# A change to a kernel

A Trainium2 kernel in Tile. Each change is traced through the code before it is run; then its result is given, and at the end why.

## The inputs

From the reference program:

~~~python
D_MODEL = 1024
BATCH = 1
SEQ = 256
DEPTH = 2
HEAD_DIM = 64
DSA_HEADS = 4
DSA_TOPK = 256
IDX_HEADS = 8
IDX_DIM = 32
FOX_HEADS = 6
NSA_HEADS = 6
NSA_KV_GROUPS = 2
NSA_HPG = NSA_HEADS // NSA_KV_GROUPS
NSA_CMP_LEN = 32
NSA_CMP_STRIDE = 16
NSA_SEL_BLOCK = 64
NSA_SEL_N = 16
NSA_WINDOW = 512
NSA_Q_BLOCK = 64
Q_BLOCK = 128
ROPE_THETA = 10000.0
LN_EPS = 1e-5
ALPHA = (2.0 * DEPTH) ** 0.25
BETA = (8.0 * DEPTH) ** -0.25
DSA_W = DSA_HEADS * HEAD_DIM
FOX_W = FOX_HEADS * HEAD_DIM
NSA_W = NSA_HEADS * HEAD_DIM
NSA_KV_W = NSA_KV_GROUPS * HEAD_DIM
MIX_W = DSA_W + FOX_W + NSA_W
IN_WIDTH = sum(w for _, w in IN_SPLITS)
kernel_name = "hybrid_dsa_fox_nsa_parallel_heads"
_drawn_inputs = setup_inputs
def setup_inputs(seed: int = 0) -> dict:
    key = jax.random.key(seed)
    ks = jax.random.split(key, 12)
    D = D_MODEL
    L = NSA_CMP_LEN
    nrm = lambda k, shape, s: jax.random.normal(k, shape, jnp.float32) * s
    return {
        "x": nrm(ks[0], (BATCH, SEQ, D), 1.0),
        "c": nrm(ks[1], (BATCH, D), 1.0),
        "w_ada": nrm(ks[2], (DEPTH, D, 3 * D), 0.1 * D ** -0.5),
        "b_ada": nrm(ks[3], (DEPTH, 3 * D), 0.01),
        "w_in": nrm(ks[4], (DEPTH, D, IN_WIDTH), D ** -0.5),
        "b_f": jax.random.uniform(ks[5], (DEPTH, FOX_HEADS), jnp.float32, 1.0, 4.0),
        "cmp_pe": nrm(ks[6], (DEPTH, 2, L, HEAD_DIM), 0.1),
        "cmp_w1": nrm(ks[7], (DEPTH, 2, L * HEAD_DIM, HEAD_DIM), (L * HEAD_DIM) ** -0.5),
        "cmp_w2": nrm(ks[8], (DEPTH, 2, HEAD_DIM, HEAD_DIM), HEAD_DIM ** -0.5),
        "w_out": nrm(ks[9], (DEPTH, MIX_W, D), BETA * MIX_W ** -0.5),
        "ln_g": 1.0 + nrm(ks[10], (DEPTH, D), 0.01),
        "ln_b": nrm(ks[11], (DEPTH, D), 0.01),
    }
def setup_inputs(seed=0):
    import zlib
    import numpy as np
    out = dict(_drawn_inputs(seed))
    spreads = {}
    factors = {'b_ada': 8.0, 'b_f': 2.689, 'cmp_pe': 8.0, 'ln_g': 4.035, 'ln_b': 3.914}
    for name, (base, spread) in spreads.items():
        noise = np.random.default_rng([zlib.crc32(name.encode()), seed]).standard_normal(out[name].shape)
        drawn = base * np.exp(spread * noise) if base else spread * noise
        out[name] = __import__('jax').numpy.asarray(drawn.astype(out[name].dtype))
    for name, factor in factors.items():
        out[name] = (out[name] * factor).astype(out[name].dtype)
    return out
~~~

## The kernel

This version passes the check below. Parts that the changes do not touch are left out, as marked.

~~~python
import math
from contextlib import ExitStack
import numpy as np
import concourse.bass as bass
import concourse.tile as tile
from concourse import mybir
from concourse._compat import with_exitstack
F32 = mybir.dt.float32
F32R = mybir.dt.float32r
BF16 = mybir.dt.bfloat16
ALU = mybir.AluOpType
AF = mybir.ActivationFunctionType
AX = mybir.AxisListType
PSUM = bass.MemoryType.PSUM
P = 128
S = 256
D = 1024
NK = D // P
DEPTH = 2
HD = 64
NC_CMP = 15
TOPK = 64
ALPHA = (2.0 * DEPTH) ** 0.25
EPS = 1e-5
NEG = -1.0e30
FILL = -3.0e38
TAKEN = -3.4e38
SPLITS = (
# ... lines 29 to 35 left out
COL = {}
# ... lines 37 to 40 left out
IN_WIDTH = _o
NSA_HEAD_ORDER = (0, 3, 1, 4, 2, 5)
NSA_PERM = np.concatenate([np.arange(h * HD, (h + 1) * HD) for h in NSA_HEAD_ORDER])
MIX_PERM = np.concatenate([np.arange(256), 640 + NSA_PERM, np.arange(256, 640)])
VCOLS = np.concatenate([COL[n] for n in ("dsa_v", "nsa_vs", "nsa_vw", "fox_v")])
CHUNKS = {
# ... lines 47 to 51 left out
TILES = [COL["nsa_kc"], COL["nsa_vc"]]
# ... lines 53 to 55 left out
GATE_TILES = [COL["gate"][MIX_PERM][i * P:(i + 1) * P] for i in range(8)]
FIRST = [("AB", "CD")] * 7 + [("AB", "C", "D")]
def stream_plan():
    plan, off = {}, 0
    def put(key, n):
        nonlocal off
        plan[key] = (off, n)
        off += n
# ... lines 64 to 82 left out
PLAN, TOT = stream_plan()
def build_stream(w_ada, w_in, w_out, cmp_w1, cmp_w2):
    out = np.empty((P, TOT), w_in.dtype)
    def put(key, a):
        off, n = PLAN[key]
        out[:, off:off + n] = a.reshape(P, n)
# ... lines 89 to 111 left out
def rope_tables(dim):
    half = dim // 2
    inv = (np.float32(10000.0) ** (-np.arange(half, dtype=np.float32) / np.float32(half))).astype(np.float32)
    ang = np.arange(S, dtype=np.float32)[:, None] * inv[None, :]
    c, s = np.cos(ang), np.sin(ang)
    cf = np.concatenate([c, c], 1).reshape(2, P, dim).transpose(1, 0, 2)
    sf = np.concatenate([-s, s], 1).reshape(2, P, dim).transpose(1, 0, 2)
    return np.ascontiguousarray(cf, np.float32), np.ascontiguousarray(sf, np.float32)
# ... lines 120 to 130 left out
    fill = np.where(causal < 0, FILL, 0.0).astype(np.float32)
# ... lines 132 to 150 left out
def bcast(ap, axis, n):
    return ap.unsqueeze(axis).to_broadcast([*ap.shape[:axis], n, *ap.shape[axis:]])
def stream_order():
    o = []
    def chunk(c, l):
        o.extend((c, l, q) for q in range(4))
    def ada(l, j):
        o.extend(("ada", l, j, h) for h in range(2))
    def adag(l, j):
        o.extend(("ada", l, 2 * j + i, 2) for i in range(2))
    def tiles(l, i):
        o.append(("T", l, i))
# ... lines 163 to 191 left out
        for _, keys in extra:
# ... lines 193 to 196 left out
class Order:
    LAT = dict(P=0.22, A=0.14, V=0.13, G=0.16)
    def __init__(self, caps):
        self.free_at = {e: 0.0 for e in "PAVG"}
        self.caps = dict(caps)
        self.slots = {k: [0.0] * n for k, n in caps.items()}
        self.ev = {}
        self.tasks = []
        self.seq = 0
        self.now = 0.0
        self.room = {}
        self.used = {}
    def spawn(self, gen, prio):
        self.seq += 1
        t = dict(gen=gen, prio=prio, seq=self.seq, ready=self.now, req=None)
        self.tasks.append(t)
        self._next(t)
    def _next(self, t):
        try:
            t["req"] = next(t["gen"])
        except StopIteration:
            self.tasks.remove(t)
    def set(self, *name):
        self.ev[name] = self.now
    def release(self, tag, n=1):
        cls = None
        if isinstance(tag, tuple):
            tag, cls = tag
            self.used[tag, cls] -= n
        self.slots[tag].extend([self.now] * n)
# ... lines 227 to 259 left out
    def _key(t):
        p = t["prio"]
        return (p() if callable(p) else p, t["seq"])
    def run(self):
        while True:
# ... lines 265 to 284 left out
            self._next(t)
def pr(name, l):
    return PR.get(f"{name}{l}", PR.get(name))
def fmm(*cols):
    return sum(max(c, 128) for c in cols) / 600.0
def rmm(cols, n=1):
    return n * cols / 2400.0
def cact(n, ptr=0):
    return 0.08 + 0.00087 * n + 0.093 * ptr
def cvec(n, k=1):
    return k * (0.08 + 0.00107 * n)
def cfast(n, k=1):
    return k * (0.08 + 0.00055 * n)
def cpool(n):
    return 0.1 + 0.0022 * n
RW = [6, 5]
PR = dict(zn='VV', upart=4, ul='VVVV', nrm='AAAA', cord='ABDC', t1q=0, cuts=(0, 512, 1024), oq=(0, 1, 2, 3), tord=(0, 1, 2, 3, 4, 5, 6, 7, 8, 9, 10, 11, 12, 13, 14, 15), gpp=(0, 1), res=-3.5, warm=10, tol=0.1, ada_at=(12, 0.25), adag_at=((0, 0.5), (11, 1)), ow=(512, 256), aff=0, tw=512, nact=((0, 0), (1, 0), (0, 1), (1, 1)), pro='', gp0=(0, 1), gp1=(0, 1), acc=4, s=2, pt=1, o=3, ms=3, side=8, topk=3, idx=2, dec=0.5, cmp=1.2, nsa=1.6, dsa=1.7, fox=1.8, gate=4, gate1=6, ada=6, main=10, ev=0, split=4, nahead=2, acc1=1.5, cmp1=3, dec0=1.45, nsa1=1.6, topk1=6, nsa0=1.3, dec1=0.5, idx1=0.3, tord1=(2, 3, 4, 5, 6, 7, 0, 1, 8, 9, 10, 11, 12, 13, 14, 15), dsa0=1.4, oq0=(1, 0, 2, 3), cmp0=1.2, fox1=1.5, dsa1=1.7, fox0=1.1, oq1=(1, 2, 3, 0), topk0=3, tord0=(0, 1, 2, 3, 4, 5, 6, 7, 8, 9, 10, 11, 12, 13, 14, 15), idx0=2, nrm1='AAAA', nrm0='AAAA', t1q0=0, t1q1=0)
@with_exitstack
def trunk(ctx: ExitStack, tc: tile.TileContext, xT, x, crow, wst, bcol, lncol, lnrow, bf_b, pe_b,
          cst, cstb, selm, out, offs):
    nc = tc.nc
    RAW, WH = RW
    V, A, T, G = nc.vector, nc.scalar, nc.tensor, nc.gpsimd
    con = ctx.enter_context(tc.tile_pool(name="con", bufs=1))
    wp = ctx.enter_context(tc.tile_pool(name="wp", bufs=1))
    act = ctx.enter_context(tc.tile_pool(name="act", bufs=1))
    sm = ctx.enter_context(tc.tile_pool(name="sm", bufs=1))
    pp = ctx.enter_context(tc.tile_pool(name="pp", bufs=1, space=PSUM))
    ctx.enter_context(tc.manual_schedule())
    SB = {"chunk": 3, "roped": 2, "osb": 6, "sg": 4, "p": 4, "pT": 4, "t2k": 3, "iacc": 2, "u": 2}
    CAP = {"abc": 8, "acc": PR["acc"], "s": PR["s"], "pt": PR["pt"], "o": PR["o"], "ms": PR["ms"], "ad": 1}
    od = Order({"b": 8, "wh": WH, **SB})
    uid = [0]
    def nm(s):
        uid[0] += 1
        return f"{s}_{uid[0]}"
    def bank(cls, n=1):
        return ("R", "b", n, cls, CAP[cls])
    def unbank(cls, n=1):
        od.release(("b", cls), n)
    def lock(tag, n=1):
        return ("R", tag, n, None, 0)
    def until(*names):
        return ("U", names)
    def ps(*shape):
        n = int(np.prod(shape))
        t = pp.tile([P, 512], F32, tag="b", name=nm("b"), bufs=8)
        v = t[:, :n]
        if len(shape) == 2:
            v = v.rearrange("p (a b) -> p a b", b=shape[1])
        elif len(shape) == 3:
            v = v.rearrange("p (a b c) -> p a b c", b=shape[1], c=shape[2])
        return v
    def buf(tag, *shape):
        return act.tile([P, *shape], F32, tag=tag, name=nm(tag), bufs=SB[tag])
    def small(shape, name, bufs=2, dt=F32, pool=None):
        return (pool or sm).tile(shape, dt, tag=name, name=nm(name), bufs=bufs)
    c_row = act.tile([P, D], F32, tag="row", name="c_row", bufs=1)
    c_sb = c_row[0:1, :]
    cbc = con.tile([P, D], F32, name="cbc")
    A.dma_start(cbc[:, 512:], crow[:, 512:].to_broadcast([P, 512]))
    nc.sync.dma_start(c_sb, crow)
    ones = act.tile([P, S], F32, tag="f1", name="ones", bufs=1)[0:1, 0:P]
    V.memset(ones, 1.0)
    hot = act.tile([P, 512], BF16, tag="f0", name="hot", bufs=1)
    V.memset(hot, 0.0)
    bcol_sb = con.tile([P, DEPTH, 8, 3], F32, name="bcol_sb")
    A.dma_start(bcol_sb, bcol)
    ident_f = con.tile([P, P], F32, name="ident_f")
    A.dma_start(ident_f, selm)
    cf = con.tile([P, cst.shape[1]], F32, name="cf")
    cb = con.tile([P, cstb.shape[1]], BF16, name="cb")
    xT_sb = act.tile([P, 8, S], F32, tag="mH", name="xT_sb")
    x_sb = act.tile([P, 2, D], F32, tag="x", name="x_sb")
    lncol_sb = con.tile([P, DEPTH, 2, 8], F32, name="lncol_sb")
    G.dma_start(lncol_sb, lncol)
    bf_sb = con.tile([P, DEPTH, 6], F32, name="bf_sb")
    G.dma_start(bf_sb, bf_b.to_broadcast([P, DEPTH, 6]))
    w2_sb = con.tile([P, DEPTH, HD], F32, name="w2_sb")
    pe_sb = con.tile([P, DEPTH, 2, 16], F32, name="pe_sb")
# ... lines 365 to 367 left out
    fixed = {("rope",): (cf[:, :nt], cst[:, :nt]), ("masks",): (cf[:, nt:], cst[:, nt:]), ("cb",): (cb, cstb),
             ("x",): (x_sb, x), ("pe",): (pe_sb, pe_b)}
    for l, (o, n) in enumerate(w2):
        fixed["w2", l] = (w2_sb[:, l, :], wst[:, o:o + n])
    for j in range(8):
        fixed["xt", j] = (xT_sb[:, j, :], xT[:, j, :])
    def cv(name):
        o, shp = offs[name]
        n = int(np.prod(shp))
        v = cf[:, o:o + n]
        if len(shp) == 2:
            v = v.rearrange("p (a b) -> p a b", b=shp[1])
        elif len(shp) == 3:
            v = v.rearrange("p (a b c) -> p a b c", b=shp[1], c=shp[2])
        return v
    cos64, sin64, cos32, sin32 = cv("c64"), cv("s64"), cv("c32"), cv("s32")
    tri, causal, fill, cmask = (cv(k) for k in ("tri", "causal", "fill", "cm"))
    ident = ident_f
    ident_b = cb[:, 0:P]
    diag_b = cb[:, P:2 * P]
    esel_b = cb[0:96, 2 * P:2 * P + 6 * P].rearrange("p (h q) -> p h q", q=P)
    mods = [con.tile([P, 8, 3], F32, name=f"mod{l}") for l in range(DEPTH)]
# ... lines 390 to 394 left out
    def load_more():
        while nload[0] < len(order):
            key = order[nload[0]]
            if key in fixed:
                nc.sync.dma_start(*fixed[key])
                dma[0] += 0.5
                nload[0] += 1
                od.ev["raw", key] = dma[0]
                continue
            if live[0] == RAW:
                return
            o, n = PLAN[key]
            t = wp.tile([P, 1024], F32, tag="raw", name=nm("raw"), bufs=RAW)
# ... lines 408 to 411 left out
            dma[0] = max(dma[0] + n * P * 4 / 0.355e6, issue + 2.2 + n * P * 4 / 0.355e6)
            od.ev["raw", key] = dma[0]
            nload[0] += 1
            live[0] += 1
    def raw_done(n=1):
        live[0] -= n
        slot_at.extend([od.now] * n)
        load_more()
# ... lines 420 to 422 left out
    def split_prio():
        return lambda: (-1 if nsplit[0] - consumed[0] < PR["nahead"] else PR["split"])
    def lo_prio(i):
        return lambda: (-1 if i - consumed[0] < PR["nahead"] else PR["split"])
    def split_hi():
        for key in splits:
            yield until(("raw", key))
            yield lock("wh")
            n = loaded[key].shape[1]
            yield ("A", cact(n))
            h = wp.tile([P, 1024], F32R, tag="wh", name=nm("wh"), bufs=WH)
            A.copy(h[:, :n], loaded[key])
# ... lines 435 to 440 left out
    def split_lo(key, on_pool):
        yield until(("wh", key))
        n = loaded[key].shape[1]
        yield ("G", cpool(n)) if on_pool else ("V", cvec(n) - 0.04)
        raw = loaded.pop(key)
        h = ready[key]
        lo = wp.tile([P, 1024], F32R, tag="wl", name=nm("wl"), bufs=WH)
# ... lines 448 to 455 left out
    def piece(key, n):
        return tuple(v.rearrange("p (k n) -> p k n", n=n) for v in ready[key])
    def piece_done(key):
        del ready[key]
        consumed[0] += 1
        od.release("wh")
    def mm3(o, ah, al, bh, bl, start, stop):
        T.matmul(o, ah, bh, start=start, stop=False)
        T.matmul(o, ah, bl, start=False, stop=False)
        T.matmul(o, al, bh, start=False, stop=stop)
    def spread_c():
        od.ev["crow"] = 2.4
        yield until("crow")
        yield bank("ad")
        yield ("P", 2 * fmm(512))
        pc = ps(512)
        T.matmul(pc, ones, c_sb[:, 0:512], start=True, stop=True)
        yield ("A", cact(512))
        A.copy(cbc[:, 0:512], pc)
        unbank("ad")
        od.set("c")
        yield bank("ad")
        yield ("P", PR["warm"] * 512 / 1200)
        pw = ps(512)
        for i in range(PR["warm"]):
            T.matmul(pw, hot[:, 0:P], hot, start=True, stop=True)
        unbank("ad")
    def ada_gemv(l, j, h):
        key = ("ada", l, j, h)
        yield until(("raw", key), ("c",))
        yield ("V", 1.14)
        w = loaded.pop(key)
        V.scalar_tensor_tensor(w, w, 1.0, cbc, op0=ALU.mult, op1=ALU.mult, accum_out=mods[l][:, j, h:h + 1])
        raw_done()
    def ada_first():
        for j in range(8):
            for h in range(2):
                yield from ada_gemv(0, j, h)
            if j == 0:
                yield ("V", 0.15)
                for i in (0, 2):
                    V.tensor_scalar(bcol_sb[:, :, :, i], bcol_sb[:, :, :, i], 1.0, None, op0=ALU.add)
            yield ("V", 0.1)
            m = mods[0][:, j, 0:2]
            V.tensor_tensor(m, m, bcol_sb[:, 0, j, 0:2], op=ALU.add)
            od.set("mod", 0, j)
    def ada_second():
        for j in range(8):
            for h in range(2):
                yield from ada_gemv(1, j, h)
        yield ("V", 0.6)
        m, ln = mods[1], lncol_sb[:, 0]
        V.tensor_tensor(m[:, :, 0:2], m[:, :, 0:2], bcol_sb[:, 1, :, 0:2], op=ALU.add)
        tmp = small([P, 8], "modt", 1)
        V.tensor_tensor(tmp, ln[:, 1, :], m[:, :, 0], op=ALU.mult)
        V.tensor_tensor(m[:, :, 1], m[:, :, 1], tmp, op=ALU.add)
        V.tensor_tensor(m[:, :, 0], m[:, :, 0], ln[:, 0, :], op=ALU.mult)
        od.set("fold")
    Gr = {}
    def gate_task(l):
# ... lines 516 to 518 left out
        m = mods[l][:, :, 2]
        V.tensor_tensor(m, m, bcol_sb[:, l, :, 2], op=ALU.add)
        Gr[l] = small([P, D], "row", 1, pool=act)
        for n in range(2):
            yield bank("ad")
            yield ("P", 4 * fmm(128))
            rows = ps(4, P)
            for i in range(4):
                T.matmul(rows[:, i, :], mods[l][:, 4 * n + i, 2:3].to_broadcast([P, P]), ident_f, start=True,
                         stop=True)
            yield ("A", cact(512))
            A.copy(Gr[l][:, 512 * n:512 * n + 512], rows.rearrange("p a b -> p (a b)"))
            unbank("ad")
            od.set("grow", l, n)
    def rope(dst, src, nh, dim, t, E=None):
        E = E or V
        cosf, sinf = (cos64, sin64) if dim == 64 else (cos32, sin32)
        hf = dim // 2
        x3 = src.rearrange("p (h d) -> p h d", d=dim)
        d3 = dst.rearrange("p (h d) -> p h d", d=dim)
        tmp = small([P, 384], "ropeg" if E is G else "ropet", 1)
        t3 = tmp[:, :nh * dim].rearrange("p (h d) -> p h d", d=dim)
        E.tensor_tensor(d3, x3, bcast(cosf[:, t, :], 1, nh), op=ALU.mult)
        E.tensor_tensor(t3[:, :, :hf], x3[:, :, hf:], bcast(sinf[:, t, :hf], 1, nh), op=ALU.mult)
        E.tensor_tensor(t3[:, :, hf:], x3[:, :, :hf], bcast(sinf[:, t, hf:], 1, nh), op=ALU.mult)
        E.tensor_tensor(dst, dst, tmp[:, :nh * dim], op=ALU.add)
    def qk_tile(tag):
        return act.tile([P, S], F32, tag=tag, name=nm(tag), bufs=1)
    def to_cols(dst_list, t):
        n = len(dst_list)
        yield bank("pt")
        yield ("P", 0.11 * n)
        pt = ps(n, P)
        for i, (dst, lhs, scale) in enumerate(dst_list):
            T.transpose(pt[:, i, :], lhs, ident)
        yield ("A", n * cact(P))
        for i, (dst, lhs, scale) in enumerate(dst_list):
            d = dst[:, t * P:(t + 1) * P]
            if scale is None:
                A.copy(d, pt[:, i, :])
            else:
                A.mul(d, pt[:, i, :], scale)
        unbank("pt")
    def stats_finish(st, gate=None):
        r = small([P, *st.shape[1:]], f"rinv{len(st.shape)}", 6)
        V.tensor_scalar(r, st, 1e-30, None, op0=ALU.max)
        V.reciprocal(r, r)
        if gate is not None:
            V.tensor_tensor(r, r, gate, op=ALU.mult)
        return r
    def head_exp(so, a, nmx, st, ev, box):
        yield lock("p")
        yield ("V", cvec(128) + cvec(256) - 0.04)
        for t in range(2):
            V.tensor_reduce(nmx[:, t, a:a + 1], so[:, P * t:P * t + P * (t + 1)], axis=AX.X, op=ALU.max, negate=True)
        yield ("A", cact(128, 2) + cact(256, 2) - 0.07)
        p_sb = buf("p", 384)
        for t in range(2):
            A.activation(p_sb[:, P * t:P * t + P * (t + 1)], so[:, P * t:P * t + P * (t + 1)], AF.Exp,
                         bias=nmx[:, t, a:a + 1], accum_out=st[:, t, a:a + 1])
        unbank("s")
        box.append(p_sb)
        od.set(*ev)
    def head_pt(l, p_sb, r, a, ev, out_):
        for t in range(2):
            n = P * (t + 1)
            blk = p_sb[:, P * t:P * t + n]
            eng = pr("nrm", l)[2 * a + t]
            yield (eng, {"A": cact(n, 1), "V": 0.06 + cfast(n), "G": cpool(n)}[eng])
            if eng == "A":
                A.mul(blk, blk, r[:, t, a:a + 1])
            elif eng == "V":
                V.tensor_scalar(blk, blk, r[:, t, a:a + 1], None, op0=ALU.mult)
            else:
                G.tensor_tensor(blk, blk, r[:, t, a:a + 1].to_broadcast([P, n]), op=ALU.mult)
        yield bank("pt")
        yield lock("pT")
        yield ("P", 0.33)
        pt = ps(3, P)
        for i in range(3):
            T.transpose(pt[:, i, :], p_sb[:, P * i:P * i + P], ident)
        od.release("p")
        yield ("A", cact(384) - 0.04)
        pT = buf("pT", 384)
        A.copy(pT, pt.rearrange("p a b -> p (a b)"))
        unbank("pt")
        out_.append(pT)
        od.set(*ev)
    def attn_pair(l, qT, kT, vs, obox, first, last, mask=None, cum=None, gate=None, prio=1):
        yield until(("raw", ("cb",)))
        yield bank("s", 2)
        yield ("P", 2 * fmm(128, 256) + (0.35 if mask is not None else 0.24) + (0.35 if cum is not None else 0))
        sp = [ps(384) for _ in range(2)]
        for t in range(2):
            nk = P * (t + 1)
            for a in range(2):
                r = slice(64 * a, 64 * a + 64)
                T.matmul(sp[a][:, P * t:P * t + nk], qT[r, t * P:(t + 1) * P], kT[r, :nk], start=True, stop=False,
                         skip_group_check=True)
            for a in range(2):
                so = sp[a][:, P * t:P * t + nk]
                if cum is not None:
                    T.matmul(so, esel_b[:, cum[1] + a, :], cum[0][:, :nk], start=False, stop=False,
                             skip_group_check=True)
                if mask is not None:
                    T.matmul(so, ident_b, mask[:, P * t:P * t + nk], start=False, stop=True, skip_group_check=True)
                else:
                    T.matmul(so[:, nk - P:], ident_b, diag_b, start=False, stop=True, skip_group_check=True)
        nmx = small([P, 2, 2], "nmx", 6)
        st = small([P, 2, 2], "st", 6)
        evs = [(nm("exp"),) for _ in range(2)]
        ps_ = [[], []]
        for a in range(2):
            od.spawn(head_exp(sp[a], a, nmx, st, evs[a], ps_[a]), prio)
        yield until(*evs)
        yield ("V", 0.35 + (0.12 if gate is not None else 0))
        r = stats_finish(st, gate)
        evs = [(nm("head"),) for _ in range(2)]
        outs = [[], []]
        for a in range(2):
            od.spawn(head_pt(l, ps_[a][0], r, a, evs[a], outs[a]), prio)
        yield until(*evs)
        yield ("P", fmm(128, 256))
        if first:
            obox.append(ps(S))
        O = obox[0]
        for kt in range(2):
            for a in range(2):
                T.matmul(O[64 * a:64 * a + 64, P * kt:], vs(a, kt), outs[a][0][:, 256 * kt:256 + 128 * kt],
                         start=(first and kt == 0), stop=(last and kt == 1), skip_group_check=True)
        od.release("pT", 2)
    def layer(l, uH, uL):
        iw_sb = small([P, 2, 8], "iw", 1)
        f_sb = small([P, 2, 6], "f", 1)
        g_sb = small([P, 2, 18], "g", 1)
        gates = g_sb.rearrange("p t (b h) -> p t b h", h=6)
        vall = act.tile([P, 2, 704], F32, tag="vall", name=nm("vall"), bufs=1)
        iqT = [qk_tile("q0"), qk_tile("q1")]
        ikT = qk_tile("q2")
        dqT = [qk_tile("q3"), qk_tile("q4")]
        dkT = qk_tile("q5")
# ... lines 660 to 663 left out
        def gate_sig(t):
            yield ("V", 0.39)
            V.tensor_scalar(g_sb[:, t, :], g_sb[:, t, :], 1.0, None, op0=ALU.add)
            V.reciprocal(g_sb[:, t, :], g_sb[:, t, :])
            od.set("g", l, t)
        def evac_A(t, pa, cls):
            yield lock("chunk")
            yield ("A", cact(320) + cact(192) + cact(18))
            ca = buf("chunk", 512)
            A.copy(ca[:, :320], pa[:, :320])
            A.copy(vall[:, t, 0:192], pa[:, 320:512])
            A.activation(g_sb[:, t, :], pa[:, 302:320], AF.Exp, scale=-1.0)
            unbank(cls)
            od.set("va", l, t)
            od.spawn(gate_sig(t), 2)
            yield until(("raw", ("rope",)))
            yield lock("roped")
            yield ("V", 0.2 + cvec(288, 3) + 0.1 + cvec(128))
            V.tensor_scalar(iw_sb[:, t, :], ca[:, 288:296], float(np.float32(8 ** -0.5)), None, op0=ALU.mult)
            V.tensor_tensor(f_sb[:, t, :], ca[:, 296:302], bf_sb[:, l, :], op=ALU.add)
            rp = buf("roped", 384)
            rope(rp[:, :288], ca[:, :288], 9, 32, t)
            ik4 = small([P, 4, 32], "ik4", 2)
            V.tensor_copy(ik4, bcast(rp[:, 256:288], 1, 4))
            od.release("chunk")
            od.set("f", l, t)
            yield from to_cols([(iqT[0], rp[:, 0:128], None), (iqT[1], rp[:, 128:256], None), (ikT, ik4, None)], t)
            od.release("roped")
            od.set("idx", l, t)
        def evac_B(t, pa, cls):
            yield lock("chunk")
            yield ("A", cact(320) + cact(192))
            ca = buf("chunk", 512)
            A.copy(ca[:, :320], pa[:, :320])
            A.copy(vall[:, t, 192:384], pa[:, 320:512])
            unbank(cls)
            od.set("vb", l, t)
            yield until(("raw", ("rope",)))
            yield lock("roped")
            onp = "B" in pr("pro", l)
            yield ("G", cpool(320) * 4.2 + 0.3) if onp else ("V", cvec(320, 3) + 0.1 + cvec(128))
            rp = buf("roped", 384)
            rope(rp[:, :320], ca[:, :320], 5, 64, t, G if onp else V)
            dk2 = small([P, 2, 64], "dk2", 2)
            (G if onp else V).tensor_copy(dk2, bcast(rp[:, 256:320], 1, 2))
            od.release("chunk")
            yield from to_cols([(dqT[0], rp[:, 0:128], 0.125), (dqT[1], rp[:, 128:256], 0.125), (dkT, dk2, None)], t)
            od.release("roped")
            od.set("dsa", l, t)
        def evac_C(t, pa, cls):
            yield lock("chunk")
            yield ("A", 2 * cact(256))
            ca = buf("chunk", 512)
            A.copy(ca[:, :256], pa[:, :256])
            A.copy(vall[:, t, 384:640], pa[:, 256:512])
            unbank(cls)
            od.set("vc", l, t)
            yield until(("raw", ("rope",)))
            yield lock("roped")
            yield ("G", cpool(256) * 4.2) if "C" in pr("pro", l) else ("V", cvec(256, 3) + 0.1)
            rp = buf("roped", 384)
            rope(rp[:, :256], ca[:, :256], 4, 64, t, G if "C" in pr("pro", l) else V)
            od.release("chunk")
            yield from to_cols([(ksT, rp[:, 0:128], None), (kwT, rp[:, 128:256], None)], t)
            od.release("roped")
            od.set("nsk", l, t)
        def raw_q(ca, t):
            yield from to_cols([(nrT[i], ca[:, P * i:P * i + P], 0.125) for i in range(3)], t)
            od.release("chunk")
            od.set("nsr", l, t)
        def evac_D(t, pa, cls):
            yield lock("chunk")
            yield ("A", cact(384) + cact(64))
            ca = buf("chunk", 512)
            A.copy(ca[:, :384], pa[:, :384])
            A.copy(vall[:, t, 640:704], pa[:, 384:448])
            unbank(cls)
            od.set("vd", l, t)
            yield until(("raw", ("rope",)))
            yield lock("roped")
            yield ("G", cpool(384) * 4.2) if "D" in pr("pro", l) else ("V", cvec(384, 3) + 0.1)
            rp = buf("roped", 384)
            rope(rp, ca[:, :384], 6, 64, t, G if "D" in pr("pro", l) else V)
            od.spawn(raw_q(ca, t), 1)
            yield from to_cols([(nqT[i], rp[:, P * i:P * i + P], 0.125) for i in range(3)], t)
            od.release("roped")
            od.set("nsq", l, t)
        EV = dict(A=evac_A, B=evac_B, C=evac_C, D=evac_D)
        mask = small([P, 384], "dmask", 1, dt=BF16)
        def idx_acc(acc, rl, hp, t, nk, ev):
            yield ("V", cvec(nk, 2) + 0.22)
            for a in range(2):
                h = hp + 4 * a
                V.scalar_tensor_tensor(acc, rl[:, a, :], iw_sb[:, t, h:h + 1],
                                       fill[:, 2 * P - nk:] if h == 0 else acc, op0=ALU.mult, op1=ALU.add)
            od.release("t2k")
            od.set(*ev)
        def indexer(t):
            yield until(("idx", l, 0), ("idx", l, 1), ("raw", ("masks",)))
            yield lock("iacc")
            nk = P * (t + 1)
            acc = buf("iacc", S)[:, :nk]
            evs = []
            for hp in range(4):
                yield bank("ms")
                yield lock("t2k")
                yield ("P", fmm(nk, nk))
                sp = ps(2, nk)
                r = slice(32 * hp, 32 * hp + 32)
                for a in range(2):
                    T.matmul(sp[:, a, :], iqT[a][r, t * P:(t + 1) * P], ikT[r, :nk], start=True, stop=True,
                             skip_group_check=True)
                yield ("A", cact(2 * nk))
                rl = buf("t2k", 2, S)[:, :, :nk]
                A.activation(rl, sp, AF.Relu)
                unbank("ms")
                evs.append((nm("ia"),))
                if hp:
                    yield until(evs[hp - 1])
                od.spawn(idx_acc(acc, rl, hp, t, nk, evs[hp]), pr("idx", l))
            yield until(*evs)
            od.set("scored", l, t)
            od.spawn(topk(acc, t, nk), pr("topk", l))
        def topk(acc, t, nk):
            for r in range(TOPK // 8):
                yield ("V", 2 * (0.13 + 0.00107 * nk))
                m8 = small([P, 8], "m8", 4)
                V.max(m8, acc)
                V.match_replace(acc, m8, acc, TAKEN)
            yield ("V", cvec(nk) + cfast(nk))
            V.tensor_scalar(acc, acc, TAKEN, NEG, op0=ALU.not_equal, op1=ALU.mult)
            V.tensor_tensor(mask[:, P * t:P * t + nk], acc, causal[:, 2 * P - nk:], op=ALU.add)
            od.release("iacc")
            od.set("mask", l, t)
        cum = small([96, S], "cum", 1, dt=BF16)
        def decay():
            yield until(("f", l, 0), ("f", l, 1), ("raw", ("masks",)))
            ax = small([P, 2, 6], "fx1", 1)
            e = small([P, 2, 6], "fx2", 1)
            u1 = small([P, 2, 6], "fx3", 1)
            lg = small([P, 2, 6], "fx4", 1)
            d = small([P, 2, 6], "fx5", 1)
            yield ("V", 0.1)
            V.scalar_tensor_tensor(ax, f_sb, -1.0, f_sb, op0=ALU.mult, op1=ALU.max)
            yield ("A", 0.25)
            A.activation(e, ax, AF.Exp, scale=-1.0)
            G.memset(cum, 0.0)
            yield ("V", 0.1)
            V.tensor_scalar(u1, e, 1.0, None, op0=ALU.add)
            yield ("A", 0.25)
            A.activation(lg, u1, AF.Ln)
            yield ("V", 1.07)
            V.scalar_tensor_tensor(d, u1, -1.0, e, op0=ALU.add, op1=ALU.subtract)
            V.reciprocal(u1, u1)
            V.tensor_tensor(d, d, u1, op=ALU.mult)
            V.tensor_tensor(lg, lg, d, op=ALU.subtract)
            V.scalar_tensor_tensor(lg, f_sb, 0.0, lg, op0=ALU.min, op1=ALU.subtract)
            yield bank("ms")
            yield ("P", fmm(256, 128))
            cps = ps(S)[0:6, :]
            T.matmul(cps, lg[:, 0, :], tri, start=True, stop=False, skip_group_check=True)
            T.matmul(cps[:, P:], lg[:, 1, :], tri[:, :P], start=False, stop=True, skip_group_check=True)
            yield ("A", cact(256))
            A.copy(cum[0:6, :], cps)
            yield lock("t2k")
            yield ("V", 0.9)
            rem = buf("t2k", S)[0:6, :]
            V.tensor_tensor(rem, cps, cum[0:6, :], op=ALU.subtract)
            unbank("ms")
            V.tensor_copy(cum[32:38, :], rem)
            V.tensor_tensor(cum[64:70, :], rem, cum[32:38, :], op=ALU.subtract)
            od.release("t2k")
            od.set("cum", l)
        def finish_pair(i, box):
            yield lock("osb")
            yield ("A", cact(256))
            osb[i] = buf("osb", S)
            A.copy(osb[i], box[0])
            unbank("o")
            od.set("o", l, i)
        def dsa_pair(i, prio):
            yield until(("va", l, 0), ("va", l, 1), ("dsa", l, 0), ("dsa", l, 1), ("mask", l, 0), ("mask", l, 1))
            yield bank("o")
            box = []
            yield from attn_pair(l, dqT[i], dkT, lambda a, kt: vall[:, kt, 0:64], box, True, True, mask=mask, prio=prio)
            yield from finish_pair(i, box)
        kv = small([P, 2, 3, S], "kv", 1, pool=act)
# ... lines 851 to 854 left out
        def evac_kv(i, acc):
            yield ("A", 4 * cact(256))
            for g in range(2):
                A.copy(kv[0:64, i, g, :], acc[64 * g:64 * g + 64, :])
                A.copy(kv[64:128, i, g, 0:S - 1], acc[64 * g:64 * g + 64, 1:S])
            if i == 0:
                A.copy(kv[:, :, 2, 0:32].rearrange("p i (m r) -> p i m r", r=2)[:, :, :, 0], pe_sb[:, l])
            unbank("acc")
            od.set("kv", l, i)
        def compress():
            yield until(("raw", ("pe",)), ("raw", ("w2", 1)), ("kv", l, 0), ("kv", l, 1), ("raw", ("w1", l, 0)), ("raw", ("w1", l, 1)))
            yield bank("ms")
            w1s = [loaded.pop(("w1", l, i)).rearrange("p (m h) -> p m h", h=HD) for i in range(2)]
            for m0 in range(0, 16, 4):
                yield ("P", 0.62)
                if m0 == 0:
                    hps = ps(3, NC_CMP)
                for m in range(m0, m0 + 4):
                    for i in range(2):
                        rhs = kv[:, i, :, 2 * m:2 * m + 225:16]
                        T.matmul(hps[64 * i:64 * i + 64], w1s[i][:, m, :], rhs, start=(m == 0), stop=(m == 15),
                                 skip_group_check=True)
            raw_done(2)
            hb = small([P, 1], "hb", 1)
# ... lines 879 to 883 left out
            yield ("A", 0.1)
            A.copy(hb, hps[:, 2, 0:1])
            yield ("V", 0.15)
            V.tensor_scalar(ht, hps[:, 0:2, :], hb, None, op0=ALU.add)
            unbank("ms")
            yield ("A", 0.15)
            A.activation(he, ht, AF.Exp, scale=-1.0)
            yield ("V", 0.85)
            V.tensor_scalar(he, he, 1.0, None, op0=ALU.add)
            V.reciprocal(he, he)
            V.tensor_tensor(hid[:, :, :, :NC_CMP], bcast(ht, 2, 3), bcast(he, 2, 3), op=ALU.mult)
            yield bank("ms", 2)
            yield ("P", fmm(1, 1, 1))
            kc_ps = ps(NC_CMP)
            for g in range(2):
                T.matmul(kc_ps[64 * g:64 * g + 64, :], w2_sb[0:64, l, :], hid[0:64, g, 0, :NC_CMP], start=True,
                         stop=True, skip_group_check=True)
            vc_ps = ps(2, HD)
            for g in range(2):
                T.matmul(vc_ps[0:96, g, :], hid[64:128, g], w2_sb[64:128, l, :], start=True, stop=True,
                         skip_group_check=True)
            yield ("A", 0.5)
            for g in range(2):
                A.copy(kc_sb[64 * g:64 * g + 64, g, :], kc_ps[64 * g:64 * g + 64, :])
            A.copy(vc_sb, vc_ps[0:96])
            unbank("ms", 2)
            od.set("kc", l)
        def cmp_scores(t):
            yield until(("kc", l), ("nsr", l, t), ("g", l, t))
            yield bank("ms")
            yield ("P", fmm(1, 1, 1))
            sc = ps(3, 2, NC_CMP)
            for j in range(3):
                T.matmul(sc[:, j], nrT[j][:, t * P:(t + 1) * P], kc_sb, start=True, stop=True, skip_group_check=True)
            pc = small([P, 2, 3, 32], "pc", 2)
            G.memset(pc, 0.0)
# ... lines 920 to 922 left out
            for g in range(2):
                V.tensor_tensor(pv[:, 3 * g:3 * g + 3], sc[:, :, g, :], bcast(cmask[:, t, 0, :NC_CMP], 1, 3),
                                op=ALU.add)
            unbank("ms")
            V.tensor_reduce(mx, pv, axis=AX.X, op=ALU.max)
            V.tensor_tensor(pv, pv, bcast(mx, 2, NC_CMP), op=ALU.subtract)
# ... lines 929 to 931 left out
            V.tensor_tensor(pv, pv, bcast(cmask[:, t, 1, :NC_CMP], 1, 6), op=ALU.mult)
            V.tensor_reduce(mx, pv, axis=AX.X, op=ALU.add)
            r = stats_finish(mx, gates[:, t, 0, :])
            V.tensor_tensor(pc.rearrange("p g j c -> p (g j) c")[:, :, :NC_CMP], pv, bcast(r, 2, NC_CMP),
                            op=ALU.mult)
            yield bank("ms")
            yield ("P", 0.22)
            pt = ps(2, P)
            for g in range(2):
                T.transpose(pt[0:96, g, :], pc[:, g], ident)
            yield ("A", cact(256))
            A.copy(pcT[0:96, :, t * P:(t + 1) * P], pt[0:96])
            unbank("ms")
            od.set("cmp", l, t)
        def nsa_pair(j, prio):
            yield until(*[(e, l, t) for e in ("nsq", "nsk", "g", "va", "vb") for t in range(2)])
            yield bank("o")
            box = []
            for b, kT in ((1, ksT), (2, kwT)):
# ... lines 951 to 954 left out
            yield until(("cmp", l, 0), ("cmp", l, 1))
            yield ("P", fmm(256))
            O = box[0]
            for g in range(2):
                r = slice(32 * j, 32 * j + NC_CMP)
                T.matmul(O[64 * g:64 * g + 64, :], vc_sb[r, g, :], pcT[r, g, :], start=False, stop=True,
                         skip_group_check=True)
            yield from finish_pair(2 + j, box)
        fT = {}
        def evac_fox(i, acc):
            p, q = divmod(i - 2, 2)
            yield ("A", cact(256))
            t = qk_tile(f"f{i}")
            if q == 0:
                A.copy(t, acc)
            else:
                A.mul(t, acc, 0.125)
            unbank("acc")
            fT[p, q] = t
            od.set("fx", l, i)
        def fox_pair(i, prio):
            yield until(*[(e, l, t) for e in ("vb", "vc", "vd") for t in range(2)])
            yield until(("cum", l), ("fx", l, 2 + 2 * i), ("fx", l, 3 + 2 * i))
            yield bank("o")
            box = []
            yield from attn_pair(l, fT[i, 1], fT[i, 0],
                                 lambda a, kt: vall[:, kt, 320 + 128 * i + 64 * a:384 + 128 * i + 64 * a], box,
                                 True, True, cum=(cum, 2 * i), prio=prio)
            yield from finish_pair(5 + i, box)
        mix = []
        def out_gate(i, acc):
            yield lock("sg")
            yield ("A", cact(256))
            sg = buf("sg", S)
            A.activation(sg, acc, AF.Tanh, scale=0.5)
            yield ("V", cvec(256))
            V.scalar_tensor_tensor(sg, sg, 1.0, acc, op0=ALU.add, op1=ALU.mult)
            unbank("acc")
            yield until(("o", l, i), *([("aff", 0), ("aff", 1)] if l else []))
            if not mix:
                mix.extend(act.tile([P, 8, S], F32R, tag=tag, name=nm(tag)) for tag in ("mH", "mL"))
            mH, mL = mix
            yield ("V", cvec(256))
            V.scalar_tensor_tensor(sg, sg, 0.5, osb[i], op0=ALU.mult, op1=ALU.mult)
            od.release("osb")
            yield ("A", cact(256))
            A.copy(mH[:, i, :], sg)
            yield ("V", cvec(256))
            V.tensor_tensor(mL[:, i, :], sg, mH[:, i, :].bitcast(F32), op=ALU.subtract)
            od.release("sg")
            od.set("m", l, i)
        def proj_tok(c, t_outer=False):
            n = len(CHUNKS[c])
            yield bank("acc", 2)
            accs = [ps(n) for _ in range(2)]
            units = [(t, q) for t in range(2) for q in range(4)] if t_outer else \
                    [(t, q) for q in range(4) for t in range(2)]
            for t, q in units:
# ... lines 1013 to 1015 left out
                for k in (2 * q, 2 * q + 1):
                    ts = slice(t * P, (t + 1) * P)
                    mm3(accs[t], uH[:, k, ts], uL[:, k, ts], h[:, k % 2, :], lo[:, k % 2, :], k == 0, k == 7)
                if t == 1:
# ... lines 1020 to 1022 left out
        def proj_col(i, evac):
            yield bank("acc")
            acc = ps(S)
            key = ("T", l, i)
            yield until(("w", key))
            for hh in range(2):
                yield ("P", rmm(S, 12))
                h, lo = piece(key, P)
                for k in range(4 * hh, 4 * hh + 4):
                    mm3(acc, h[:, k, :], lo[:, k, :], uH[:, k, :], uL[:, k, :], k == 0, k == 7)
            piece_done(key)
            od.spawn(evac(acc), 0)
        for t in (1, 0):
            od.spawn(indexer(t), pr("idx", l))
        od.spawn(decay(), pr("dec", l))
        od.spawn(compress(), pr("cmp", l))
        for t in range(2):
            od.spawn(cmp_scores(t), pr("cmp", l))
        for j in range(3):
            od.spawn(nsa_pair(j, pr("nsa", l) + 0.01 * j), pr("nsa", l) + 0.01 * j)
        for i in range(2):
            od.spawn(dsa_pair(i, pr("dsa", l) + 0.01 * i), pr("dsa", l) + 0.01 * i)
        for i in range(3):
            od.spawn(fox_pair(i, pr("fox", l) + 0.01 * i), pr("fox", l) + 0.01 * i)
        od.spawn(gate_task(l), PR["gate1" if l else "gate"])
        if l == 0:
            yield bank("abc", 8)
            accs = {c: [ps(len(CHUNKS[c])) for t in range(2)] for c in "ABCD"}
            for j in range(8):
                yield until(("uk", j))
                for grp in FIRST[j]:
# ... lines 1054 to 1058 left out
                    for cc in grp:
                        cs = slice(0, n) if cc == grp[0] else slice(n, n + len(CHUNKS[cc]))
                        for t in range(2):
                            ts = slice(t * P, (t + 1) * P)
                            mm3(accs[cc][t], uH[:, j, ts], uL[:, j, ts], h[:, cs], lo[:, cs], j == 0, j == 7)
                    piece_done(key)
# ... lines 1065 to 1072 left out
        evac = [evac_kv] * 2 + [evac_fox] * 6
        for i in pr("tord", l):
            yield from proj_col(i, lambda acc, i=i: evac[i](i, acc) if i < 8 else out_gate(i - 8, acc))
        stats = small([P, 2, 4, 6], "bn", 1)
        def resid(t, o, w, acc):
            yield until(("grow", l, o // 512))
            yield lock("t2k")
            xs = x_sb[:, t, o:o + w]
            yield ("V", cvec(w))
            tmp = buf("t2k", 512)[:, :w]
            V.tensor_tensor(tmp, acc, Gr[l][:, o:o + w], op=ALU.mult)
            unbank("acc")
            yield ("V", cvec(w, 2))
            V.scalar_tensor_tensor(xs, xs, ALPHA, tmp, op0=ALU.mult, op1=ALU.add)
            for i in range(0, w, 256):
                V.bn_stats(stats[:, t, (o + i) // 256, :], xs[:, i:i + 256])
            od.release("t2k")
            if o + w < D:
                return
# ... lines 1092 to 1098 left out
            V.bn_aggr(mv, stats[:, t].rearrange("p n s -> p (n s)"))
            V.tensor_scalar(ve, mv[:, 1:2], EPS, None, op0=ALU.add)
            od.set("res", l, t)
            od.spawn(rsqrt(t, ve, rs, rm, tq), -3)
            if l + 1 < DEPTH:
# ... lines 1104 to 1109 left out
                for q in range(2):
                    xs = x_sb[:, t, 512 * q:512 * q + 512]
                    if PR["zn"][q] == "A":
                        yield ("A", cact(512, 1))
                        A.activation(xs, xs, AF.Identity, bias=nb, scale=tq)
                    else:
# ... lines 1116 to 1121 left out
            else:
                cuts = PR["cuts"]
                for i, (o0, o1) in enumerate(zip(cuts, cuts[1:])):
                    od.spawn(tail(t, o0, o1, mu, tq, i), -2)
        def tail_first(mu, tq):
            nb = small([P, 1], "nb", 2)
            yield until(("rs", l, 0))
            yield ("V", 0.08)
            V.scalar_tensor_tensor(nb, mu, -1.0, tq, op0=ALU.mult, op1=ALU.mult)
            for h in range(2):
                xs = x_sb[:, 0, 512 * h:512 * h + 512]
                yield ("A", cact(512, 2))
                A.activation(xs, xs, AF.Identity, bias=nb, scale=tq)
                od.spawn(tail_pool(xs, h), 6)
        def tail_pool(xs, h):
            for i, op in enumerate((ALU.mult, ALU.add)):
                yield ("G", cpool(512))
                G.tensor_tensor(xs, xs, rows[l][i][:, 512 * h:512 * h + 512], op=op)
            nc.sync.dma_start(out[:, 0, 512 * h:512 * h + 512], xs)
        def rsqrt(t, ve, rs, rm, tq):
            yield ("A", 0.5)
            A.activation(rs, ve, AF.Ln)
            A.activation(rs, rs, AF.Exp, scale=-0.5)
            A.mul(rm[:, 0:1], rs, -0.5)
            A.mul(rm[:, 1:2], rs, 1.5)
            yield ("V", 0.54)
            V.scalar_tensor_tensor(tq, rs, rs, ve, op0=ALU.mult, op1=ALU.mult)
            V.tensor_scalar(tq, tq, rm[:, 0:1], rm[:, 1:2], op0=ALU.mult, op1=ALU.add)
            od.set("rs", l, t)
        def tail(t, o0, o1, mu, tq, i):
            xs = x_sb[:, t, o0:o1]
            yield ("V", cvec(o1 - o0))
            V.scalar_tensor_tensor(xs, xs, mu, rows[l][0][:, o0:o1], op0=ALU.subtract, op1=ALU.mult)
            yield until(("rs", l, t))
            yield ("V", cvec(o1 - o0))
            V.scalar_tensor_tensor(xs, xs, tq, rows[l][1][:, o0:o1], op0=ALU.mult, op1=ALU.add)
            (A if i % 2 else nc.sync).dma_start(out[:, t, o0:o1], xs)
        if l + 1 == DEPTH:
            ln_rows(l)
        for n in range(2):
            w = PR["ow"][n]
            oq = pr("oq", l)
            for t in range(2):
                both = t == 1 and w < 512 and pr("t1q", l)
                accs = []
                for i in range(512 // w):
# ... lines 1168 to 1193 left out
    def u_tiles(l):
        uHs[l] = act.tile([P, 8, S], F32R, tag="uH", name=nm("uH"), bufs=1)
        uLs[l] = act.tile([P, 8, S], F32R, tag="uL", name=nm("uL"), bufs=1)
# ... lines 1197 to 1227 left out
    def u_part(q, i, pt, u, t):
        j = 4 * q + i
        sc, sh = mods[1][:, j, 0:1], mods[1][:, j, 1:2]
        if i < PR["upart"]:
            yield ("A", cact(128, 2))
            A.activation(u[:, i, :], pt[:, i, :], AF.Identity, bias=sh, scale=sc)
        else:
            yield ("V", 0.18 + 0.00107 * 128)
            V.tensor_scalar(u[:, i, :], pt[:, i, :], sc, sh, op0=ALU.mult, op1=ALU.add)
        od.set("up", t, q, i)
    def u_block(q, pt, t):
# ... lines 1239 to 1247 left out
        E = PR["ul"][2 * t + q]
        yield (E, cvec(512) if E == "V" else cpool(512))
        (V if E == "V" else G).tensor_tensor(uL1[:, 4 * q:4 * q + 4, ts], u, uH1[:, 4 * q:4 * q + 4, ts].bitcast(F32), op=ALU.subtract)
# ... lines 1251 to 1253 left out
    def ln_rows(l):
        both = act.tile([P, 2, D], F32, tag="uL" if l else "mL", name=nm("lnr"), bufs=1)
        rows[l] = [both[:, i, :] for i in range(2)]
        for i in range(2):
            nc.sync.dma_start(both[:, i, :], lnrow[l, i:i + 1, :].to_broadcast([P, D]))
        od.ev["lnr", l] = od.now + 5
    def affine(t):
        yield until(("res", 0, 0), ("res", 0, 1), ("zn", t, 1), ("ub", t, 0), ("ub", t, 1))
        if 0 not in rows:
            ln_rows(0)
        yield until(("lnr", 0))
        for h in range(2):
            sl = slice(512 * h, 512 * h + 512)
            xs = x_sb[:, t, sl]
            for i, op in enumerate((ALU.mult, ALU.add)):
                yield ("G", cpool(512))
                G.tensor_tensor(xs, xs, rows[0][i][:, sl], op=op)
        od.set("aff", t)
    def stream():
        yield from layer(0, uHs[0], uLs[0])
        yield until(("u", 1, 0))
        yield from layer(1, uHs[1], uLs[1])
# ... lines 1276 to 1304 left out
def kernel(**inputs):
# ... lines 1306 to 1310 left out
    for name, a in host.items():
        arrays[f"in_{name}_dram"] = a
        args[name] = nc.dram_tensor(f"in_{name}_dram", a.shape, mybir.dt.from_np(a.dtype), kind="ExternalInput").ap()
    args["out"] = nc.dram_tensor("out_0_dram", (P, 2, D), F32, kind="ExternalOutput").ap()
# ... lines 1315 to 1320 left out
~~~

## The check

Each version is built for the chip and then run in the instruction-level simulator with its race detector on. The run must end, and the outputs must be finite and agree with the reference within bounds. A version can fail by a data race, a semaphore race, a deadlock, NaN or inf, wrong values, a read of memory that it has not written, or a refusal by the build. The simulator fills memory that was never written with NaN and refuses most reads of bytes that still belong to an earlier tile. Tile gives a tile its slot at its first write; tiles of one tag take their slots in the order in which the code first writes them, while other ready work may be reordered; a deadlock over slots is found when the kernel is built. The race detector takes semaphore waits and drains, with what follows from them, as order. Queue order serves between TensorE's matmuls and transposes, except in the row-tile case below; on another engine it does not order a compute instruction's write after an earlier compute instruction's read, whatever the distance. It also counts as data races, when nothing orders them, two engines on one PSUM bank and 32-partition quadrant, reads included; two matmuls from different row tiles of one tiling mode into one bank and quadrant; and two Pool instructions in which different Q7 cores both read or both write the same 16 partitions, the cores being counted from each operand's start partition. A wait on an engine's compute instruction covers its earlier compute instructions. Most reads of SBUF or PSUM bytes last written under another tensor's name are refused, padding included.

## Change 1, to the kernel above

~~~diff
--- before.py
+++ after.py
@@ -750,12 +750,15 @@
             od.set("nsq", l, t)
         EV = dict(A=evac_A, B=evac_B, C=evac_C, D=evac_D)
         mask = small([P, 384], "dmask", 1, dt=BF16)
-        def idx_acc(acc, rl, hp, t, nk, ev):
-            yield ("V", cvec(nk, 2) + 0.22)
-            for a in range(2):
-                h = hp + 4 * a
-                V.scalar_tensor_tensor(acc, rl[:, a, :], iw_sb[:, t, h:h + 1],
-                                       fill[:, 2 * P - nk:] if h == 0 else acc, op0=ALU.mult, op1=ALU.add)
+        def idx_acc(acc, rl, hps, t, nk, before, ev):
+            if before:
+                yield until(before)
+            for i, hp in enumerate(hps):
+                yield ("V", cvec(nk, 2) + 0.11)
+                for a in range(2):
+                    h = hp + 4 * a
+                    V.scalar_tensor_tensor(acc, rl[:, i, a, :], iw_sb[:, t, h:h + 1],
+                                           fill[:, 2 * P - nk:] if h == 0 else acc, op0=ALU.mult, op1=ALU.add)
             od.release("t2k")
             od.set(*ev)
         def indexer(t):
@@ -763,24 +766,27 @@
             yield lock("iacc")
             nk = P * (t + 1)
             acc = buf("iacc", S)[:, :nk]
+            per = 2 - t
             evs = []
-            for hp in range(4):
-                yield bank("ms")
-                yield lock("t2k")
-                yield ("P", fmm(nk, nk))
-                sp = ps(2, nk)
-                r = slice(32 * hp, 32 * hp + 32)
+            for h0 in range(0, 4, 2 * per):
+                yield bank("ms", 2)
+                yield lock("t2k", 2)
+                yield ("P", 1.0)
+                sps = [ps(per, 2, nk) for _ in range(2)]
                 for a in range(2):
-                    T.matmul(sp[:, a, :], iqT[a][r, t * P:(t + 1) * P], ikT[r, :nk], start=True, stop=True,
-                             skip_group_check=True)
-                yield ("A", cact(2 * nk))
-                rl = buf("t2k", 2, S)[:, :, :nk]
-                A.activation(rl, sp, AF.Relu)
-                unbank("ms")
-                evs.append((nm("ia"),))
-                if hp:
-                    yield until(evs[hp - 1])
-                od.spawn(idx_acc(acc, rl, hp, t, nk, evs[hp]), pr("idx", l))
+                    for i in range(2 * per):
+                        r = slice(32 * (h0 + i), 32 * (h0 + i) + 32)
+                        T.matmul(sps[i // per][:, i % per, a, :], iqT[a][r, t * P:(t + 1) * P], ikT[r, :nk],
+                                 start=True, stop=True, skip_group_check=True)
+                for i in range(2):
+                    yield ("A", cact(512))
+                    rl = buf("t2k", per, 2, nk)
+                    A.activation(rl, sps[i], AF.Relu)
+                    unbank("ms")
+                    before = evs[-1] if evs else None
+                    evs.append((nm("ia"),))
+                    hps = [h0 + per * i + j for j in range(per)]
+                    od.spawn(idx_acc(acc, rl, hps, t, nk, before, evs[-1]), pr("idx", l))
             yield until(*evs)
             od.set("scored", l, t)
             od.spawn(topk(acc, t, nk), pr("topk", l))
~~~

### Trace

1. The diff, hunk by hunk.
- `idx_acc`: takes a list `hps` and an event `before`; waits on `before` inside the task; reads `rl[:, i, a, :]` and `iw_sb[:, t, h:h + 1]`; writes `acc` (tag `iacc`); still one `od.release("t2k")` per task.
- `indexer`: `per = 2 - t`; the loop steps by `2 * per`; it takes `bank("ms", 2)` and `lock("t2k", 2)`; two PSUM tiles `ps(per, 2, nk)` of tag `b` per trip; `2 * 2 * per` matmuls per trip into `sps[i // per][:, i % per, a, :]`; two Relu activations into `buf("t2k", per, 2, nk)`; two `idx_acc` tasks per trip.

2. Shapes. For t = 0: nk = 128, per = 2, `range(0, 4, 4)` gives one trip, h0 = 0. Each `ps(2, 2, 128)` has n = 512 fp32, which is 2 KiB, one bank. For t = 1: nk = 256, per = 1, `range(0, 4, 2)` gives h0 = 0 and 2. Each `ps(1, 2, 256)` also has n = 512. Both go through the three-axis rearrange of `ps`. The `rl` tile is [128, 2, 2, 128] or [128, 1, 2, 256] fp32, 2048 bytes a partition, equal to the old `buf("t2k", 2, S)`. SBUF use is unchanged and no matmul output crosses a bank.

3. The matmuls for t = 1, which is spawned first (`for t in (1, 0)`). Trip h0 = 0 issues: a = 0, i = 0, rows 0:32, into `sps[0][:, 0, 0, :]`; a = 0, i = 1, rows 32:64, into `sps[1][:, 0, 0, :]`; a = 1, i = 0, rows 0:32, into `sps[0][:, 0, 1, :]`; a = 1, i = 1, rows 32:64, into `sps[1][:, 0, 1, :]`. Trip h0 = 2 gives rows 64:96 to its `sps[0]` and rows 96:128 to its `sps[1]`. Do two row tiles share a bank here? With per = 1, `i // per` equals i, so each row tile has a tile of its own, and two live tiles of tag `b` are two banks. Within a bank both matmuls start at the same operand partition, where TensorE queue order serves. For t = 1 the question closes on `sps[i // per]`.

4. The matmuls for t = 0, the single trip, `for i in range(2 * per)` with i = 0..3:
- a = 0, i = 0: rows 0:32, `sps[0][:, 0, 0, :]`, columns 0:128.
- a = 0, i = 1: rows 32:64, `sps[0][:, 1, 0, :]`, columns 256:384.
- a = 0, i = 2: rows 64:96, `sps[1][:, 0, 0, :]`, columns 0:128.
- a = 0, i = 3: rows 96:128, `sps[1][:, 1, 0, :]`, columns 256:384.
- a = 1 repeats the four at columns 128:256 and 384:512.

The operands are `iqT[a][r, t * P:(t + 1) * P]` and `ikT[r, :nk]`, both starting at partition `32 * (h0 + i)`, with a contraction of 32. The Trainium skill, TensorE: Matmul & The Clock Gate, states that the row position of a matmul follows the start partition of its operands and that such matmuls in distinct row groups run concurrently. So i = 0 and i = 1 are different row tiles of the same 32-row tiling mode.

5. Do those two meet in one bank and quadrant? Both outputs are views of `sps[0]`, one `pp.tile([P, 512], F32, tag="b")`. The stationary operand has 128 columns, so each output covers partitions 0:128, all four quadrants. The Trainium skill, PSUM — Partial Sum Buffer, states that different row tiles may not access one bank at the same time, that software must synchronise them, and that the collision does not depend on the columns addressed. Disjoint columns 0:128 and 256:384 therefore do not separate them.

6. Is there an order between them? The two `T.matmul` calls are neighbours on the TensorE queue. Between two TensorE instructions on one tile, Tile supplies queue order only; it adds no semaphore. The `yield ("P", 1.0)` comes once before all eight and only drives the `Order` model. No instruction of another engine lies between i = 0 and i = 1: the first `A.activation(rl, sps[i], AF.Relu)` follows all eight matmuls. Each matmul reads `iqT[a]` and `ikT`, and waits for those reads are on ScalarE, which says nothing about the preceding matmul. The check does not accept queue order between different row tiles of one tiling mode in one bank and quadrant. The old loop held r fixed for one `sp = ps(2, nk)`, which kept one row tile per bank, and that property is gone for t = 0. The pair i = 0, i = 1 on `sps[0]` is a PSUM conflict, and so is i = 2, i = 3 on `sps[1]`, in both layers.

7. Values, apart from the conflict. Every matmul has `start=True, stop=True`; a start clears the written-bits of the bank and leaves the data, and nothing accumulates afterwards, so all 512 columns of each bank are written once before the Relu reads them. For t = 0, `hps` is [0, 1] for i = 0 and [2, 3] for i = 1, matching `sps[0]` (rows 0:64) and `sps[1]` (rows 64:128). For t = 1, `hps` is [0], [1], then [2], [3]. The head order is 0, 4, 1, 5, 2, 6, 3, 7 as before, and h == 0 still comes first and reads `fill`, so `acc` is written before it is read.

8. The chain on `acc`. The first task has `before = None`; each later task holds `evs[-1]`, a non-empty tuple, and yields `until(before)`, the same form as the old `until(evs[hp - 1])`. The VectorE writes to `acc` are traced in head order, and Tile places their waits. Each `rl` is a fresh tile written whole by the Relu before `idx_acc` reads it.

9. Slot accounting. Per trip, `bank("ms", 2)` is met by two `unbank("ms")` calls, and `lock("t2k", 2)` by two `od.release("t2k")` calls. The cap `ms=3` admits a request of 2, and `t2k` has 3 slots. Can requests form a cycle? An indexer holding two `ms` banks waits for two `t2k` slots, which `idx_acc` tasks, needing only VectorE and earlier events, give back, as do `decay` and the other indexer once they hold theirs. `decay` holds one `ms` bank while it waits for one `t2k` slot, released by the same tasks; with three slots one of the two waiters can always go on. The lines of `_unblock` and `run` that grant the requests are partly left out. The printed counts balance and show no cycle.

10. Weighing. Shapes, space, indices and counts close, so the build is expected to succeed and the values would be right. The one fault is that of steps 4 to 6: in `indexer(0)` adjacent matmuls from row tiles at partitions 0 and 32 write the bank of `sps[0]` on the same quadrants with only queue order between them. It is present on every schedule and is met in layer 0, well before any output. The forecast is a data race of the PSUM bank kind.

Verdict before the run: it fails with a data race (chance of passing: 4 in 100).

### Result

The version failed with a data race.

~~~text
PsumBankConflict: PSUM bank conflict (core 0): PE WRITE(b_209_939) and the earlier PE WRITE(b_209_939) both use PSUM bank 1, partitions 0-31, and nothing orders them: the earlier instruction is PE instruction #368 and engine PE is only synchronized with PE instructions through #347. PSUM collision: two Tensor Engine matmuls from different row tiles (stationary operands at SBUF partitions 0 and 32, tiling mode 32x128) write the same PSUM bank quadrant (partitions 0-127 and 0-127) without ordering. The PE array runs different row tiles of one tiling mode concurrently; on trn2 this is NRT error 1004 (PSUM_COLLISION) at 4 or more fp32 columns per matmul and silently wrong sums at 1-2 columns.
Prior Instruction I-941 :  PE Matmult out=[dt.float32@b_209_939_set:[[512, 128], [1, 128]]] in=[dt.float32@q2_15_119_set:[[256, 32], [1, 128]], dt.float32@q0_13_117_set:[[256, 32], [1, 128]]] start_tensor_calc=True stop_tensor_calc=True tile_size=(32, 128) tile_position=(0, 0) 
Current Instruction I-942 :  PE Matmult out=[dt.float32@b_209_939_set+256:[[512, 128], [1, 128]]] in=[dt.float32@q2_15_119_set+8192:[[256, 32], [1, 128]], dt.float32@q0_13_117_set+8192:[[256, 32], [1, 128]]] start_tensor_calc=True stop_tensor_calc=True tile_size=(32, 128) tile_position=(32, 0) 
~~~

## Trying a fix

Steps 4 to 6 found it: I-941 (partition 0) and I-942 (partition 32, offset +256) are `indexer(0)`'s i = 0 and 1 in `b_209_939`. `per = 2 - t` is at fault; each row tile needs its own bank, within `ms`'s cap of 3, for both t.

~~~diff
--- before.py
+++ after.py
@@ -767,5 +767,5 @@
             nk = P * (t + 1)
             acc = buf("iacc", S)[:, :nk]
-            per = 2 - t
+            per = 1
             evs = []
             for h0 in range(0, 4, 2 * per):
~~~

With `per = 1`, `i // per` is i, so each of a trip's two row tiles owns one bank; t = 0 now makes two trips of four matmuls, with `sps` using 256 columns. The paired banks, interleaved row tiles and detached `before` chain stay. Each trip still returns two `ms` banks and two `t2k` slots, and head order is unchanged. The remaining risk is the shifted schedule, where partly left-out scheduler lines could hide a slot deadlock or another race. Chance of passing: 91 in 100.

The patched version passed the check.

The pass confirms that `per = 1` removes the conflict and that the `Order` counts build; the patched version was not run on a chip. It cures the fault without a wait between the two matmuls. It gives up the full-bank Relu for t = 0: four of 256 columns, not two of 512, which `cact(512)` now overcharges in `Order`. "each row tile needs its own bank" is too strict: an ordering wait inside a shared bank would also serve.

## Why change 1 failed

The rule is in the message and in the Trainium skill, PSUM — Partial Sum Buffer: different row tiles may not write one bank and quadrant at once, and software must synchronise them. Queue order does not count for such a pair. The original kernel was safe because `r` was fixed for each `sp = ps(2, nk)`, so both matmuls of a bank came from one row tile. A chip would be harmed: at 128 columns per matmul the skill page gives error 1004.

The trace in hindsight. Steps 4 to 6 decided it, and they hold. The second pair named in step 6, i = 2 and i = 3 on `sps[1]`, is not reported, since the run stopped at the first; `per = 1` removes it too. Step 9 rested on lines of `Order` that are left out, part of `run` among them; the failing version and the patched version both built, so no slot deadlock arose. The values claimed in step 7 for per = 2 are not confirmed by a finished run.

To carry over. When a change packs several small-contraction matmuls into fewer PSUM tiles, list for each tile the start partition of the operands of every matmul that writes it. Two matmuls of one tiling mode at different row positions, in one bank and on a common quadrant, can collide even at disjoint columns, unless a wait or an explicit drain puts the later one after the earlier one has completed.
